# A change to a kernel

A Trainium2 kernel in raw Bass. Each change is traced through the code before it is run; then its result is given, and at the end why.

## The inputs

From the reference program:

~~~python
D_MODEL = 2048
BATCH = 1
SEQ = 256
DEPTH = 1
SSM_WIDTH = D_MODEL // 2
SSM_GROUP = 16
SSM_GROUPS = SSM_WIDTH // SSM_GROUP
SSM_STATE = 64
ATTN_WIDTH = D_MODEL - SSM_WIDTH
HEAD_DIM = 128
N_HEADS = ATTN_WIDTH // HEAD_DIM
DILATED_BRANCHES = ((128, 1), (512, 4), (2048, 16))
FFN_HIDDEN = ((8 * D_MODEL + 3 * 256 - 1) // (3 * 256)) * 256
IN_PROJ_WIDTH = SSM_WIDTH + 3 * ATTN_WIDTH
N_MOD = 6
DT_MIN = 1e-3
DT_MAX = 1e-1
NORM_EPS = 1e-6
MASK_VALUE = -1e30
DEPTH_2 = 2
GRID_W = 64
CTX_LEN = 256
ROPE_THETA = 10000.0
Q_BLOCK = 128
LN_EPS = 1e-6
RMS_EPS = 1e-6
A_HEADS = 8
A_Q_LORA = 768
A_KV_LORA = 512
A_NOPE = 128
A_ROPE = 64
A_V = 128
A_SCALE = (A_NOPE + A_ROPE) ** -0.5
B_HEADS = 8
B_KV_HEADS = 2
B_GROUP = B_HEADS // B_KV_HEADS
B_HEAD_DIM = 128
B_SCALE = B_HEAD_DIM ** -0.5
A_WIDTH = A_HEADS * A_V
B_WIDTH = B_HEADS * B_HEAD_DIM
ATTN_WIDTH_2 = A_WIDTH + B_WIDTH
C_EXPAND = 2
C_WIDTH = C_EXPAND * D_MODEL
C_GROUPS = 16
N_EVEN = (DEPTH_2 + 1) // 2
def setup_inputs(seed=0):
    out = dict(first_inputs(seed))
    for name, value in second_inputs(seed + 1).items():
        if name != "x":
            out[name + "_2"] = value
    return out
def setup_inputs(seed=0):
    import zlib
    import numpy as np
    out = dict(_drawn_inputs(seed))
    spreads = {}
    factors = {'norm1_w': 8.0,
     'ssm_a_re': 64.0,
     'ssm_a_im': 64.0,
     'ssm_log_dt': 64.0,
     'ssm_b_re': 64.0,
     'ssm_b_im': 64.0,
     'ssm_c_re': 64.0,
     'ssm_c_im': 64.0,
     'q_norm_w': 8.0,
     'k_norm_w': 8.0,
     'norm2_w': 8.0,
     'ctx_2': 8.0,
     'c_ctx_2': 5.682,
     'ada_b_2': 8.0,
     'ln_b_2': 4.135,
     'w_in_attn_2': 3.416,
     'wq_b_2': 8.0,
     'q_lora_norm_2': 8.0,
     'kv_lora_norm_2': 8.0,
     'wkv_b_2': 5.081,
     'q_norm_b_2': 24.734,
     'k_norm_b_2': 26.119,
     'w_out_attn_2': 3.517}
    for name, (base, spread) in spreads.items():
        noise = np.random.default_rng([zlib.crc32(name.encode()), seed]).standard_normal(out[name].shape)
        drawn = base * np.exp(spread * noise) if base else spread * noise
        out[name] = __import__('jax').numpy.asarray(drawn.astype(out[name].dtype))
    for name, factor in factors.items():
        out[name] = (out[name] * factor).astype(out[name].dtype)
    return out
~~~

## The kernel

This version passes the check below. Parts that the changes do not touch are left out, as marked.

~~~python
from contextlib import ExitStack
import numpy as np
import concourse.bass as bass
from concourse import mybir
P = 128
D = 2048
S = 256
TT = S // P
KT = D // P
CW = 512
F32 = mybir.dt.float32
F32R = mybir.dt.float32r
# ... lines 13 to 35 left out
U_AIN = U_CTX + 3 * UPC
# ... lines 37 to 39 left out
COLS = {}
_o = 0
for _n, _w in (("c", 16), ("c2", 16), ("cctx", 16), ("n1", 16), ("n2", 16), ("bada", 96), ("bada2", 96), ("qn", 1),
               ("kn", 1), ("ssmd", 8), ("ql", 6), ("kvl", 4), ("are", 32), ("aim", 32), ("ldt", 32), ("slope", 8)):
    COLS[_n] = slice(_o, _o + _w)
    _o += _w
NCOLS = _o
def at(n, per=0, i=None):
    return n if i is None else i * per + n
class Chain:
# ... lines 50 to 54 left out
    def wait(self):
        if self.i is None:
# ... lines 57 to 65 left out
def program(nc, dram, out):
    ctx = ExitStack()
    sem_names = {}
    def sem(name):
        if name not in sem_names:
            sem_names[name] = ctx.enter_context(nc.semaphore(name))
        return sem_names[name]
    def sb(stack, name, shape, dt=F32):
        return stack.enter_context(nc.sbuf_tensor(name, shape, dt))
    raw = sb(ctx, "raw", [P, RING, 2, CW])
    a1 = ExitStack()
    start_slots = sb(a1, "start_slots", [P, 8, 2 * CW])
    a1.close()
    whi = sb(ctx, "whi", [P, SPLITS, 2, CW], F32R)
# ... lines 80 to 86 stand in the diff
    a1.close()
    hh = sb(ctx, "hh", [P, KT, S], F32R)
    hl = sb(ctx, "hl", [P, KT, S], F32R)
    x = sb(ctx, "x", [P, TT, D])
    xacc = sb(ctx, "xacc", [P, TT, D])
    ident = sb(ctx, "ident", [P, P])
    ones = sb(ctx, "ones", [P, P])
    cols = sb(ctx, "cols", [P, NCOLS])
    cond = sb(ctx, "cond", [P, 48])
    modc = sb(ctx, "modc", [P, 192])
    modx = sb(ctx, "modx", [P, 32])
    mscalex = sb(ctx, "mscalex", [P, KT])
    mscale = sb(ctx, "mscale", [P, KT])
    stat = sb(ctx, "stat", [P, TT, 4, 6])
    mv = sb(ctx, "mv", [P, TT, 2])
    rstd = sb(ctx, "rstd", [P, TT, 1])
    ms = sb(ctx, "ms", [P, TT, 1])
    mhalf = sb(ctx, "mhalf", [P, 32])
    psum = ctx.enter_context(nc.psum_tensor("psum", [P, 8, CW], F32))
    h32 = sb(ctx, "h32", [P, 2, 2, S])
    aim2 = sb(ctx, "aim2", [P, 2, 2, PAIRS])
    msq = sb(ctx, "msq", [P, TT, 16])
    rqk = sb(ctx, "rqk", [P, TT, 16])
    neg = sb(ctx, "neg", [P, TT])
    den = sb(ctx, "den", [P, TT])
    rden = sb(ctx, "rden", [P, 2, TT])
    qcol = sb(ctx, "qcol", [P, 1])
    d4 = sb(ctx, "skip_columns", [P, PAIRS])
# ... lines 115 to 123 left out
    s_acc, s_red, s_mod = sem("ada_ops"), sem("ada_reduced"), sem("mod_ready")
    s_slot = [sem(f"ada_slot_landed{j}") for j in range(8)]
    s_zc, s_aused, s_condz, s_sel = sem("cond_windows_zero"), sem("ada_round_used"), sem("cond_windows_ready"), sem("select_ready")
    s_arow, s_atr, s_mcol = sem("ada_row"), sem("ada_row_turned"), sem("ada_columns")
    arow = h32[:].rearrange("p a b c -> p (a b c)")[:, 0:CW]
    block = ctx.enter_context(nc.Block())
    def w_rows(w, kt, kn):
        return w.rearrange("(k p) n -> p k n", p=P)[:, kt:kt + kn]
    def load(sp, u, src, w=CW, per=0, i=None):
        kn = src.shape[1]
        if i is not None or u >= RING:
            sp.wait_ge(s_lo, at(u - RING + 1, per, i))
        sp.dma_start(raw[:, u % RING, 0:kn, 0:w], src).then_inc(s_raw[u % RING], 16)
    def high(act, u, w=CW, kn=2, per=0, i=None):
        act.wait_ge(s_raw[u % RING], 16 * (u // RING + 1) + (16 if u >= U_AIN + UPC else 0))
        if i is not None or u >= SPLITS:
            act.wait_ge(s_mm, at(u - SPLITS + 1, per, i))
        nc.scalar.copy(whi[:, u % SPLITS, 0:kn, 0:w], raw[:, u % RING, 0:kn, 0:w]).then_inc(s_hi, 1)
    def low(dve, u, w=CW, kn=2, per=0, i=None):
        dve.wait_ge(s_hi, at(u + 1, per, i))
        if i is not None or u >= SPLITS:
# ... lines 145 to 147 left out
    def multiply(pe, u, tiles, kt, last_kt, w=CW, kn=2, per=0, i=None, first_kt=0):
        pe.wait_ge(s_lo, at(u + 1, per, i))
        for k in range(kn):
            for ah, al, t, bank in tiles:
                o = psum[:, bank, 0:w]
                a = slice(t * P, t * P + P)
# ... lines 154 to 168 left out
    def lat(b0):
        return [(hh, hl, t, b0 + t) for t in range(TT)]
    PE_PAIRS = (0, 1, 2, 3, 4, 5, 6, 7, 8, 9, 12, 13, 14)
    PE_SETS = ((0, 4, 1), (4, 2, 1), (6, 4, 1), (10, 3, 2))
# ... lines 173 to 205 left out
    def rounds_pe(pe, r0, r1):
        for r in range(r0, r1):
            n = r // 8
            st = next(k for k, (p0, np_, v) in enumerate(PE_SETS) if p0 <= n < p0 + np_)
            p0, np_, vectors = PE_SETS[st]
            if r == 8 * p0:
                if st == 0:
                    pe.wait_ge(s_condz, 4)
                elif SET_BANKS[st][0] == SET_BANKS[st - 1][1]:
                    pe.wait_ge(s_mcol, st)
                else:
                    pe.wait_ge(s_arow, st)
            pi = n - p0
            for e in range(2):
                _, landed, count = slot(2 * r + e)
                pe.wait_ge(landed, count)
            for half in range(2):
                for e in range(2):
                    kt, g = (2 * r + e) % 16, 2 * half + e
# ... lines 225 to 236 stand in the diff
    def set_turn_pe(pe, st):
        pe.wait_ge(s_arow, st + 1)
# ... lines 239 to 246 stand in the diff
                ins = nc.tensor.matmul(o[:, 4 * half + j], arow[:, j * P:(j + 1) * P], sel[:, half, 0:n],
                                       start=True, stop=True)
        ins.then_inc(s_atr, 1)
    def set_store_dve(dve, st):
        p0, np_, vectors = PE_SETS[st]
        c0, n = 8 * PE_PAIRS[p0], 8 * np_
# ... lines 253 to 259 stand in the diff
    def ada_src(q):
        if q < 24:
            w, c = dram["w_ada"][0], q
        elif q < 36:
            w, c = dram["ada_w_2"][0], q - 24
        else:
# ... lines 266 to 276 left out
    acc = powers[:].rearrange("p a b -> p (a b)")
    def ada_sum(dve, q, kt):
        g = pair_rank(q)
        if kt == 0 and g:
            dve.wait_ge(s_red, g)
        dve.wait_ge(s_slot[kt % 4], 16 * (SLOT_USES[1] + 4 * g + kt // 4 + 1))
        c0 = 0 if q < 24 else 16
        w, s = arawf[:, 1024 * (kt % 4):1024 * (kt % 4) + 1024], cond[:, c0 + kt:c0 + kt + 1]
        if kt == 0:
            ins = nc.vector.tensor_scalar(acc, w, s, None, ALU.mult)
        else:
# ... lines 288 to 298 stand in the diff
    def ada_store(dve, q):
        dve.wait_ge(s_red, pair_rank(q) + 1)
        bias = cols[:, COLS["bada"].start + 4 * q:COLS["bada"].start + 4 * q + 8]
        nc.vector.tensor_tensor(modc[:, 4 * q:4 * q + 8], psum[:, 6, 0:8], bias, ALU.add).then_inc(s_mod, 1)
    s_dual, s_dred = sem("two_vector_ops"), sem("two_vector_reduced")
    def dual_load(sp, kt):
# ... lines 305 to 307 left out
    def dual_sum(dve, kt):
# ... lines 309 to 312 left out
        for v in range(2):
            s = cond[:, 16 + 16 * v + kt:17 + 16 * v + kt]
            if kt == 0:
                ins = nc.vector.tensor_scalar(acc2[:, v], w, s, None, ALU.mult)
            else:
                ins = nc.vector.scalar_tensor_tensor(out=acc2[:, v], in0=w, scalar=s, in1=acc2[:, v],
                                                     op0=ALU.mult, op1=ALU.add)
# ... lines 320 to 336 stand in the diff
        for t in range(TT):
            for c in range(4):
                ch(nc.vector.bn_stats(stat[:, t, c], src[:, t, c * CW:(c + 1) * CW]))
        norm_rest_dve(dve, ch, k, src, xn, rms)
    def norm_rest_dve(dve, ch, k, src, xn, rms, beside=None):
        ch.wait()
# ... lines 343 to 356 left out
        for cs in (slice(0, CW), slice(CW, D)):
            for t in range(TT):
                if rms:
                    ins = nc.vector.tensor_scalar(xn[:, t, cs], src[:, t, cs], rstd[:, t], None, ALU.mult)
                else:
                    ins = nc.vector.tensor_scalar(xn[:, t, cs], src[:, t, cs], mv[:, t, 0:1], rstd[:, t],
# ... lines 363 to 367 left out
    def turn_pe(pe, k, xn, kn, r0=0, r1=8, banks=(4, 5)):
        pe.wait_ge(s_xn, 2 * kn + 1)
        for r in range(r0, r1):
# ... lines 371 to 374 left out
            for j in range(2):
                for t in range(TT):
                    kt = 2 * r + j
                    ins = nc.tensor.transpose(psum[:, banks[r % 2], j * S + t * P:j * S + t * P + P],
                                              xn[:, t, kt * P:(kt + 1) * P], ident[:])
# ... lines 380 to 401 left out
    def gate_dve(dve, k, col0, diag, r0=0, r1=4):
        for r in range(r0, r1):
# ... lines 404 to 406 left out
            for j in range(4):
                c = col0 + 4 * r + j
                ins = nc.vector.tensor_scalar(diag[:, r % 2, j * P:(j + 1) * P], ident[:], modc[:, c:c + 1], None,
                                              ALU.mult)
            ins.then_inc(s_diag, 1)
    def gate_pe(pe, k, diag, bank=6, r0=0, r1=4):
        for r in range(r0, r1):
# ... lines 414 to 417 left out
            nc.tensor.matmul(psum[:, bank], ones[:], diag[:, r % 2], start=True, stop=True).then_inc(s_grow, 1)
    def gate_act(act, k, row, bank=6, r0=0, r1=4):
        for r in range(r0, r1):
            act.wait_ge(s_grow, 4 * k + r + 1)
            nc.scalar.copy(row[:, r * CW:(r + 1) * CW], psum[:, bank]).then_inc(s_growc, 1)
# ... lines 423 to 465 left out
    s_mh, s_ones = sem("minus_half"), sem("ones")
    TWO_PI = 2.0 * np.pi
# ... lines 468 to 471 left out
    PI_IN = float(np.nextafter(np.float32(np.pi), np.float32(0)))
    def ssm_params_dve(dve, ch):
# ... lines 474 to 477 left out
        are, aim = cols[:, COLS["are"]], cols[:, COLS["aim"]]
        dt, lg, th, mag, kk, r, r2, cs, sn, nr, dn, zr, zi, t0, t1 = small[:15]
# ... lines 480 to 493 left out
        V.tensor_scalar(r2, r2, -1.0, float(np.pi / 2), ALU.mult, ALU.add).then_inc(s_arg, 1)
        dve.wait_ge(s_fun, 4)
        ar, ai = apow[:, 0, :, 0], apow[:, 1, :, 0]
        tt(ar, mag, cs, ALU.mult)
# ... lines 498 to 520 left out
        def double(pw, n):
            br, bi = (pw[:, q, :, n - 1:n].broadcast_to([P, PAIRS, n]) for q in range(2))
            pr, pi = pw[:, 0, :, 0:n], pw[:, 1, :, 0:n]
# ... lines 524 to 526 left out
            tt(tb, pi, bi, ALU.mult)
            tt(pw[:, 0, :, n:2 * n], ta, tb, ALU.subtract)
            tt(ta, pr, bi, ALU.mult)
            tt(tb, pi, br, ALU.mult)
# ... lines 531 to 542 left out
    def windows_dve(dve, ch):
        V = nc.vector
        for h in range(2):
            gs = slice(16 * h, 16 * h + 16)
# ... lines 547 to 556 left out
    def reads_dve(dve, ch):
# ... lines 558 to 560 left out
        for b in range(2):
            g = slice(16 * b, 16 * b + 16)
# ... lines 563 to 574 left out
    def ssm_params_act(act):
        act.wait_ge(s_const, 16)
        nc.scalar.activation(small[0], cols[:, COLS["ldt"]], ACT.Exp).then_inc(s_fun, 1)
# ... lines 578 to 596 left out
    def window_turn_pe(pe, g0, g1):
        pe.wait_ge(s_W, 1 + g0 // 8)
        for g in range(g0, g1):
            if g >= 4:
                pe.wait_ge(s_bt4, g - 3)
            for j in range(4):
                ins = nc.tensor.transpose(psum[:, g % 4, j * P:(j + 1) * P], W[:, j % 2, 2 * g + j // 2]
                                          .rearrange("p i c -> p (i c)"), ident[:])
# ... lines 605 to 627 left out
    def skip_act(act):
        for i in range(4):
            for pp in range(4):
                ins = nc.scalar.copy(d4[32 * i:32 * i + 32, pp::4], cols[32 * pp:32 * pp + 32, COLS["ssmd"]])
# ... lines 632 to 634 left out
    def u_turn_pe(pe, b):
# ... lines 636 to 640 left out
        for f in range(4):
            for t in range(TT):
                ft = 4 * b + f
                ins = nc.tensor.transpose(psum[:, 4 + f // 2, (f % 2) * S + t * P:(f % 2) * S + t * P + P],
                                          proj[:, t, ft * P:(ft + 1) * P], ident[:])
# ... lines 646 to 673 left out
    def scan(pool, ch, b):
        h = hs[:, b]
        hv = h.rearrange("p r g (c j) -> p r g c j", j=8)
        g = slice(16 * b, 16 * b + 16)
# ... lines 678 to 701 left out
        for ro, pi, ei, op in ((0, 0, 0, ALU.add), (0, 1, 1, ALU.subtract), (1, 0, 1, ALU.add), (1, 1, 0, ALU.add)):
            pw = pw4[:, pi, g, 0:7].unsqueeze(2).broadcast_to([P, 16, 7, 7])
# ... lines 704 to 706 left out
            if (ro, pi) == (1, 1):
# ... lines 708 to 747 left out
    def a1_square_act(act, qq, half):
        act.wait_ge(s_inev, 3 * half + qq + 3)
        if qq + 2 * half:
            act.wait_ge(s_sqr, qq + 2 * half)
        for t in range(TT):
            for h in range(4 * half, 4 * half + 4):
# ... lines 754 to 757 left out
    def a1_mean_dve(dve, half):
        dve.wait_ge(s_sqr, 2 * half + 2)
        v = msq[:].rearrange("p t (q h) -> p t q h", q=2)[:, :, :, 4 * half:4 * half + 4]
        nc.vector.tensor_scalar(v, v, 1.0 / HD, RMS_EPS, ALU.mult, ALU.add).then_inc(s_ms, 1)
    def a1_norms_pool(pool, half):
        pool.wait_ge(s_ms, half + 1)
        e = mhalf[:].rearrange("p (t q h) -> p t q h", t=TT, q=2)[:, :, :, 0:4]
        v, r = (a[:].rearrange("p t (q h) -> p t q h", q=2)[:, :, :, 4 * half:4 * half + 4] for a in (msq, rqk))
# ... lines 766 to 778 left out
    def a1_turn_pe(pe, h, i=None):
# ... lines 780 to 782 left out
        if i is not None or h >= 1:
            pe.wait_ge(s_qkT, at(h, 1, i))
        for qq in range(2):
            for t in range(TT):
                ins = nc.tensor.transpose(psum[:, 2, qq * S + t * P:qq * S + t * P + P], staged[:, t, qq], ident[:])
        ins.then_inc(s_qkt, 1)
    def a1_qkT_act(act, h, i=None):
        act.wait_ge(s_qc, 1)
        act.wait_ge(s_qkt, at(h + 1, 1, i))
        if i is not None or h >= 1:
            act.wait_ge(s_sc, at(h, 1, i))
        nc.scalar.activation(qkT[:, 0], psum[:, 2, 0:S], ACT.Copy, scale=qcol[:, 0:1])
        nc.scalar.activation(qkT[:, 1], psum[:, 2, S:2 * S], ACT.Copy, scale=cols[:, COLS["kn"]]).then_inc(s_qkT, 1)
    def a1_scores_pe(pe, h, i=None):
        pe.wait_ge(s_qkT, at(h + 1, 1, i))
        if i is not None or h >= 1:
# ... lines 799 to 803 left out
    def a1_max_dve(dve, ch, h, i=None):
        dve.wait_ge(s_sc, at(h + 1, 1, i))
        if i is not None or h >= 1:
            dve.wait_ge(s_pt, at(h, 1, i))
        sl = cols[:, bass.ds(at(COLS["slope"].start + h, 1, i), 1)]
# ... lines 809 to 814 left out
    def a1_exp_act(act, h, i=None):
        act.wait_ge(s_mx, at(h + 1, 1, i))
        for t in range(TT):
            ins = nc.scalar.activation(prob[:, t], prob[:, t], ACT.Exp, bias=neg[:, t:t + 1])
# ... lines 819 to 826 left out
    def a1_pturn_pe(pe, h, i=None):
# ... lines 828 to 830 left out
        if i is not None or h >= 1:
            pe.wait_ge(s_pT, at(h, 1, i))
        for kt in range(2):
            for t in range(TT):
                ins = nc.tensor.transpose(psum[:, 0, kt * S + t * P:kt * S + t * P + P],
                                          prob[:, t, kt * P:(kt + 1) * P], ident[:])
# ... lines 837 to 942 left out
    def pairs_dve(dve, u0, steps, evac=None, ch=None, ch_per=0, before_last=None):
        def step(i, first=False):
            for j in range(2 * UPC):
# ... lines 946 to 950 left out
                if i is None and j in (g, g + 1):
# ... lines 952 to 960 left out
    def pairs_pe(pe, u0, steps, s_ev, b0=0, beside=None):
        def step(i, first=False, beside=None):
            for j in range(2 * UPC):
# ... lines 964 to 966 left out
                multiply(pe, u0 + j, lat(b0 + 2 * c), 2 * (j % UPC), KT - 1, per=2 * UPC, i=i)
# ... lines 968 to 1189 left out
    def in_dve(dve, ch):
        for n in range(44):
            if n < 8:
                turn_dve(dve, 0, h32, mscale, modc[:, 0:16], n, n + 1)
# ... lines 1194 to 1258 left out
        dve.wait_ge(s_mcol, 2)
# ... lines 1260 to 1301 left out
    def gated(dve, ch, c, per, i, u0, dst, src, scale, s_ev, row, mixed_tmp, b0=0):
# ... lines 1303 to 1306 left out
        b = b0 + 2 * (c % 2)
        cs = bass.ds(at(c * CW, per * CW, i), CW)
        ch(nc.vector.tensor_tensor(mixed_tmp, psum[:, b:b + 2], row[:, cs].unsqueeze(1).broadcast_to([P, TT, CW]), ALU.mult))
        ch.wait()
        nc.vector.scalar_tensor_tensor(out=dst[:, :, cs], in0=src[:, :, cs], scalar=scale, in1=mixed_tmp,
                                       op0=ALU.mult, op1=ALU.add).then_inc(s_ev, 1)
        dve.wait_ge(s_ev, at(c + 1, per, i))
        for t in range(TT):
            ch(nc.vector.bn_stats(stat[:, t, at(c, per, i)], dst[:, t, cs]))
# ... lines 1316 to 1334 left out
    class Hidden:
        def __init__(self, name, u0, wg, wu, wd, gcol, ucol, steps, fourier):
            self.u0, self.wg, self.wu, self.wd, self.gcol, self.ucol = u0, wg, wu, wd, gcol, ucol
            self.steps, self.fourier = steps, fourier
# ... lines 1339 to 1347 left out
    def hidden_sp(sp, H, c, q=None, perq=0, lo=0):
        n = 24 if not isinstance(c, int) or c > 0 else 16
        before = (c - 1) * CW if isinstance(c, int) else sp.snap((c - 1) * CW)
        for j in range(n):
# ... lines 1352 to 1354 left out
            else:
                jj = j - 16
                rows = H.wd.rearrange("(k p) n -> k p n", p=P)[bass.ds(4 * (c - 1) + 2 * (jj % 2), 2)]
                src = rows.rearrange("k p n -> p k n")[:, :, (jj // 2) * CW:(jj // 2 + 1) * CW]
            load(sp, src=src, **H.unit(c, j))
            if not H.fourier and c == 0 and j == 15:
                sp.wait_ge(s_oev, 4)
            if H.fourier and c == 0 and j == 15:
                tables_sp(sp)
            if not H.fourier and c == 9 and j == 0:
                sp.wait_ge(s_acc, 16 * 8)
                sp.dma_start(actx, dram["ctx_2"][0].rearrange("(t p) n -> p t n", p=P)).then_inc(s_ctx, 16)
            if q is not None and j in ADA24:
                for kt in range(2 * ADA24.index(j), 2 * ADA24.index(j) + 2):
                    ada_load(sp, q, kt)
            if not H.fourier and 1 <= c <= 8:
# ... lines 1371 to 1415 left out
    def hidden_act(act, H, c):
        first = isinstance(c, int) and c == 0
        if first:
            turn_act(act, 4 if H.fourier else 1, h32, hh, 0, 4)
            high(act, **H.unit(c, 4))
        for j in range(4 if first else 0, 16 if first else 24):
            if not first:
                for r in range(2):
                    if j == PARTS_AT[H.fourier][r]:
                        hidden_high_act(act, H, c, r)
# ... lines 1426 to 1432 stand in the diff
                    gate_act(act, 1, row2, 7, r, r + 1)
            if not H.fourier and c == 10 and j in range(6, 21, 2):
                turn_act(act, 2, h32, ch_h, j // 2 - 3, j // 2 - 2)
            if H.fourier and c == 6 and j in (14, 16, 20, 22):
                r = (14, 16, 20, 22).index(j)
                gate_act(act, 3, row2, 7, r, r + 1)
            if H.fourier and j == 23:
# ... lines 1440 to 1442 left out
            if first and 5 <= j < 9:
                turn_act(act, 4 if H.fourier else 1, h32, hh, j - 1, j)
        if H.fourier and first:
# ... lines 1446 to 1452 left out
    def hidden_up_dve(dve, H, c):
        dve.wait_ge(s_mm, H.used(c, 15))
        later = not isinstance(c, int) or c >= 1
        if H.fourier:
# ... lines 1457 to 1487 left out
    def first_turn_dve(dve, H, r0, r1):
        if H.fourier:
            turn_dve(dve, 4, h32, mscale, modc[:, 144:160], r0, r1)
        else:
            turn_dve(dve, 1, h32, mscale, modc[:, 48:64], r0, r1)
    def hidden_dve(dve, H, c, q=None, perq=0, lo=0):
        first, second = (isinstance(c, int) and c == v for v in (0, 1))
        n = 16 if first else 24
        if first:
            first_turn_dve(dve, H, 0, 3)
            if H.fourier:
                low(dve, H.u0 + 3)
            first_turn_dve(dve, H, 3, 4)
        for j in range(4 if first else 0, n):
            if not first:
                for r in range(2):
                    if j == PARTS_AT[H.fourier][r]:
                        hidden_low_dve(dve, H, c, r)
                if second and j == 3 and not H.fourier:
                    hidden_up_dve(dve, H, 0)
                if not second and j in (1, 3):
                    hidden_add_dve(dve, H, c - 1, 2 + j // 2)
                if H.fourier and j == 7:
                    hidden_product_dve(dve, H, c - 1)
# ... lines 1512 to 1520 stand in the diff
                        gate_dve(dve, 1, 80, diag, 2 + (j - 15) // 2, 3 + (j - 15) // 2)
                    if j in (18, 19):
                        ctx_stats_dve(dve, chd[0], j - 18)
                    if j == 21:
                        ctx_norm_dve(dve, chd[0])
                if H.fourier and c == 6:
                    if j == 10:
# ... lines 1528 to 1530 left out
                if not H.fourier and c == 10 and j in range(4, 19, 2):
                    turn_dve(dve, 2, h32, mscalex, modx[:, 0:16], j // 2 - 2, j // 2 - 1, (7, 7))
                if second and j == 21:
                    dve.wait_ge(s_zero, 3 if H.fourier else 1)
# ... lines 1535 to 1537 left out
            if first and j < 8:
                first_turn_dve(dve, H, j, j + 1)
            if q is not None and j in ADA24:
                for kt in range(2 * ADA24.index(j), 2 * ADA24.index(j) + 2):
                    ada_sum(dve, q, kt)
            if not H.fourier and not first and c <= 8 and j in (18, 20):
# ... lines 1544 to 1550 stand in the diff
        for n in (2, 3):
            hidden_add_dve(dve, H, c - 1, n)
        hidden_product_dve(dve, H, c - 1)
        for r in range(2):
            hidden_low_dve(dve, H, c, r)
        for jj in range(8):
# ... lines 1557 to 1561 left out
    def hidden_tail_dve(dve, ch, H, n):
        cs = slice(n * CW, (n + 1) * CW)
        o = xacc[:, :, cs]
# ... lines 1565 to 1570 left out
        ch(nc.vector.tensor_tensor(o, o, row2[:, cs].unsqueeze(1).broadcast_to([P, TT, CW]), ALU.mult))
        ch.wait()
        ch(nc.vector.scalar_tensor_tensor(out=x[:, :, cs], in0=x[:, :, cs], scalar=ALPHA, in1=o, op0=ALU.mult, op1=ALU.add))
        ch.wait()
        for t in range(TT):
            ch(nc.vector.bn_stats(stat[:, t, n], x[:, t, cs]))
    def last_norm_dve(dve, ch):
# ... lines 1578 to 1587 left out
        for t in range(TT):
            for b in range(2):
                cs = slice(1024 * b, 1024 * b + 1024)
                nc.vector.scalar_tensor_tensor(out=x[:, t, cs], in0=x[:, t, cs], scalar=rstd[:, t], in1=lnb[:, cs],
                                               op0=ALU.mult, op1=ALU.add).then_inc(s_post, 1)
    def hidden_dft1_pe(pe, H, c):
# ... lines 1594 to 1596 left out
        for t in range(TT):
            for g in range(2):
                for half in range(2):
                    ins = nc.tensor.matmul(psum[:, 2 + t, g * S:(g + 1) * S],
                                           ub[:, g, half * S + t * P:half * S + t * P + P], dft[:, half],
                                           start=(half == 0), stop=(half == 1))
        ins.then_inc(H.f1, 1)
    def hidden_dft2_pe(pe, H, c):
# ... lines 1605 to 1607 left out
        for g in range(2):
            for half in range(2):
                o = psum[:, 2 + g, half * S:(half + 1) * S]
                for t in range(TT):
                    nc.tensor.matmul(o[:, 0:129], dfts[:, 2 * g + t, half * P:half * P + P], dft[:, t, 0:129],
                                     start=(t == 0), stop=(t == TT - 1))
                for t in range(TT):
                    ins = nc.tensor.matmul(o[:, 129:256], dfts[:, 2 * g + t, S + half * P:S + half * P + P], dft2[:, t, 1:128],
# ... lines 1616 to 1631 left out
    def hidden_pe(pe, H, c, q=None, perq=0, lo=0):
        first = isinstance(c, int) and c == 0
        later = not isinstance(c, int) or c >= 2
        k, kn = (4, 5) if H.fourier else (1, 1)
        if first:
            turn_pe(pe, k, xn, kn, 0, 4)
        for j in range(16 if first else 24):
# ... lines 1639 to 1652 left out
            if not first:
                if H.fourier and j == 3:
                    hidden_dft2_pe(pe, H, c - 1)
                if H.fourier and j == 19:
                    hidden_dft1_pe(pe, H, c)
            if not H.fourier and 1 <= c <= 8 and j in (5, 11, 17):
# ... lines 1659 to 1667 stand in the diff
            if H.fourier and c == 6 and j in (11, 13, 17, 19):
                r = (11, 13, 17, 19).index(j)
                gate_pe(pe, 3, diag, 7, r, r + 1)
            if not H.fourier and c == 10 and j in range(2, 17, 2):
# ... lines 1672 to 1677 stand in the diff
        c = H.steps
        if H.fourier:
            hidden_dft2_pe(pe, H, c - 1)
        for jj in range(8):
            hidden_down_pe(pe, H, c, jj, {"u": H.u0 + 24 * c - 8 + jj})
    ffn = Hidden("ffn", U_FFN, dram["w_ffn_gate"][0], dram["w_ffn_up"][0], dram["w_ffn_down"][0], 0, 0, FFN_CH, False)
    fou = Hidden("fourier", U_FOU, dram["w_in_fourier_2"][0], dram["w_in_fourier_2"][0], dram["w_out_fourier_2"][0],
# ... lines 1685 to 1692 left out
    acc2 = lng[:].rearrange("p (v n) -> p v n", v=2)
# ... lines 1694 to 1752 left out
    def ctx_norm_dve(dve, ch):
        ch(nc.vector.tensor_scalar(mscalex[:], modx[:, 16:32], 1.0, None, ALU.add))
# ... lines 1755 to 1804 left out
    def tail_dve(dve, ch, n):
        cs = slice(n * CW, (n + 1) * CW)
        o = xacc[:, :, cs]
# ... lines 1808 to 1810 left out
        nc.vector.tensor_tensor(o, o, row2[:, cs].unsqueeze(1).broadcast_to([P, TT, CW]), ALU.mult).then_inc(ffn.dv, 1)
        dve.wait_ge(ffn.dv, 4 * FFN_CH - 3 + n)
        ch(nc.vector.tensor_tensor(x[:, :, cs], x[:, :, cs], o, ALU.add))
        ch.wait()
        for t in range(TT):
            ch(nc.vector.bn_stats(stat[:, t, n], x[:, t, cs]))
    def ctx_dve(dve, ch):
# ... lines 1818 to 1822 left out
        for k in range(-8, 3 * UPC):
# ... lines 1824 to 1827 left out
            if k == 4:
                ch(nc.vector.tensor_scalar(mscale[:], modc[:, 112:128], 1.0, None, ALU.add))
                norm_rest_dve(dve, ch, 3, x, xn, False)
            if 11 <= k < 19:
                turn_dve(dve, 3, h32, mscale, modc[:, 96:112], k - 11, k - 10)
            low(dve, U_CTX + k, CTX[k // UPC][1] if k >= 0 else CW)
    AIN = ((0, 512, 0), (512, 320, 2), (768, 512, 4), (2368, 512, 0), (1344, 512, 2), (1856, 512, 4))
    def ain_sp(sp):
        w = dram["w_in_attn_2"][0]
        for a in range(6 * UPC):
            c, wd, b = AIN[a // UPC]
            u, rows = U_AIN + a, w_rows(w, 2 * (a % UPC), 2)
            if a // UPC == 1:
                load(sp, u, rows[:, :, c:c + S], S)
                sp.dma_start(raw[:, u % RING, :, S:S + ROPE], rows[:, :, 1280:1344]).then_inc(s_raw[u % RING], 16)
            else:
                load(sp, u, rows[:, :, c:c + wd], wd)
# ... lines 1845 to 1874 left out
    def z_stats_dve(dve, ch, g):
# ... lines 1876 to 1890 left out
        k = slice(0, 2) if g == 0 else slice(2, 6)
# ... lines 1892 to 1898 left out
    def z_mean_dve(dve, g):
        dve.wait_ge(s_sq, (1, 3)[g])
        k = slice(22, 30) if g == 0 else slice(6, 22)
# ... lines 1902 to 1937 left out
    def rope(ch, v, heads, n, table, tmp, done=None):
        V = nc.vector
        t = tmp[:, 0:heads * n].rearrange("p (h e) -> p h e", h=heads)
        cs = table[:, 0:n].unsqueeze(1).broadcast_to([P, heads, n])
# ... lines 1942 to 1946 left out
        ch(V.tensor_tensor(v, v, cs, ALU.mult))
        ch.wait()
        ins = V.tensor_tensor(v, v, t, ALU.add)
        ch(ins)
        ch.wait()
        if done is not None:
# ... lines 1953 to 1978 left out
    def z_pool(pool, g):
        k = (slice(0, 2), slice(2, 6), slice(22, 30), slice(6, 22))[g]
        pool.wait_ge(s_m2, g + 1)
        nc.gpsimd.tensor_tensor(r6[:, k], ms6[:, k], mhalf[:, 0:k.stop - k.start], ALU.pow).then_inc(s_r2, 1)
    def z_turn_pe(pe, r):
# ... lines 1984 to 1990 left out
        for j in range(4):
# ... lines 1992 to 1995 left out
            ins = nc.tensor.transpose(psum[:, 6 + r % 2, j * P:(j + 1) * P], src, ident[:])
        ins.then_inc(s_zt, 1)
    def z_turn_act(act, r):
        act.wait_ge(s_zt, r + 1)
        if r < 3:
            for j in range(2):
                c = COLS["ql"].start + 2 * r + j
                ins = nc.scalar.activation(cqTh[:, 2 * r + j], psum[:, 6 + r % 2, j * S:(j + 1) * S], ACT.Copy,
                                           scale=cols[:, c:c + 1])
        else:
            c = COLS["kvl"].start + r - 3
            ins = nc.scalar.activation(ckvTh[:, r - 3], psum[:, 6 + r % 2], ACT.Copy, scale=cols[:, c:c + 1])
        ins.then_inc(s_zh, 1)
    def z_turn_dve(dve, r):
        dve.wait_ge(s_zh, r + 1)
        for j in range(2 if r < 3 else 1):
            if r < 3:
                c, i0, o, h = (COLS["ql"].start + 2 * r + j, psum[:, 6 + r % 2, j * S:(j + 1) * S],
                               cqTl[:, 2 * r + j], cqTh[:, 2 * r + j])
            else:
                c, i0, o, h = COLS["kvl"].start + r - 3, psum[:, 6 + r % 2], ckvTl[:, r - 3], ckvTh[:, r - 3]
            ins = nc.vector.scalar_tensor_tensor(out=o, in0=i0, scalar=cols[:, c:c + 1], in1=h.bitcast(F32),
                                                 op0=ALU.mult, op1=ALU.subtract)
        ins.then_inc(s_zl, 1)
    def k_turn_pe(pe, r):
# ... lines 2021 to 2025 left out
        for j in range(2 if r == 0 else 4):
            if r == 0:
                ins = nc.tensor.transpose(psum[0:64, 6, j * P:(j + 1) * P], kpe[:, j], ident[:])
            else:
                ins = nc.tensor.transpose(psum[:, 8 - r, j * P:(j + 1) * P], kvb[:, j, (r - 1) * HD:r * HD], ident[:])
# ... lines 2031 to 2091 left out
    def head_turn_pe(pe, i, k):
# ... lines 2093 to 2100 left out
        for t in range(TT):
            if k < 2:
                nc.tensor.transpose(psum[:, 0, t * P:(t + 1) * P], qp[:, t, 192 * k:192 * k + 128], ident[:])
                ins = nc.tensor.transpose(psum[0:64, 0, S + t * P:S + (t + 1) * P], qp[:, t, 192 * k + 128:192 * k + 192],
                                          ident[:])
            else:
                h = head(i, k)
                ins = nc.tensor.transpose(psum[:, 0, t * P:(t + 1) * P], qb[:, t, h * HD:(h + 1) * HD], ident[:])
        if k < 2:
            for t in range(4):
                ins = nc.tensor.transpose(psum[:, 1, t * P:(t + 1) * P], kvp[:, t, 256 * k:256 * k + 128], ident[:])
        ins.then_inc(s_ta, 1)
    def head_scores_pe(pe, i, k):
# ... lines 2114 to 2117 left out
        for t in range(TT):
            a = slice(t * P, t * P + P)
# ... lines 2120 to 2125 left out
    def head_pturn_pe(pe, i, k):
# ... lines 2127 to 2131 left out
        for kt in range(4):
            for t in range(TT):
                o = (kt % 2) * S + t * P
                ins = nc.tensor.transpose(psum[:, 4 + kt // 2, o:o + P], prob2[:, t, kt * P:(kt + 1) * P], ident[:])
# ... lines 2136 to 2140 left out
        for kt in range(4):
# ... lines 2142 to 2186 left out
        ins = nc.scalar.copy(qT2[:, 0], psum[:, 0, 0:S])
# ... lines 2188 to 2191 left out
    def head_exp_act(act, i, k):
# ... lines 2193 to 2196 left out
        for t in range(TT):
            nc.scalar.activation(prob2[:, t], psum[:, 2 + t], ACT.Exp, bias=neg[:, t:t + 1],
# ... lines 2199 to 2275 left out
    def gate_mult_dve(dve, half):
        dve.wait_ge(s_ge, 2 * half + 2)
        dve.wait_ge(s_y2, 8 * half + 8)
        for b, y in enumerate((yA, qb)):
            v = y[:, :, CW * half:CW * half + CW]
# ... lines 2281 to 2372 left out
    def mid_norm_dve(dve, ch):
# ... lines 2374 to 2389 left out
        nc.vector.tensor_copy(neg[:, 0:1], cols[:, 0:1]).then_inc(s_xn, 2)
    def post_norm_dve(dve, ch, k, gain, bias):
# ... lines 2392 to 2396 left out
        for t in range(TT):
            ins = nc.vector.tensor_tensor(x[:, t], x[:, t], bias, ALU.add)
# ... lines 2399 to 2402 left out
    def rest_sp(sp):
# ... lines 2404 to 2417 left out
        pairs_sp(sp, U_AOUT + 2 * UPC, dram["w_out_attn_2"][0], 1, c0=2 * CW, order=KORD)
        fourier_steps(sp, lambda c, q, per, lo: hidden_sp(sp, fou, c, q, per, lo))
        hidden_end_sp(sp, fou)
        for t in range(TT):
            for b in range(2):
                sp.wait_ge(s_post, 3 + 2 * t + b)
                cs = slice(1024 * b, 1024 * b + 1024)
                sp.dma_start(out[0, t * P:(t + 1) * P, cs], x[:, t, cs]).then_inc(s_out, 16)
# ... lines 2426 to 2449 left out
    def rest_dve(dve, ch):
# ... lines 2451 to 2454 left out
        ch(nc.vector.tensor_scalar(mscale[:], modc[:, 160:176], 1.0, None, ALU.add))
# ... lines 2456 to 2473 left out
    def _(sp):
        sp.dma_start(cols[:], dram["cols"]).then_inc(s_const, 16)
        sp.dma_start(ident[:], dram["ident"]).then_inc(s_one, 16)
# ... lines 2477 to 2483 left out
        ffn_steps(sp, lambda c, q, per, lo: hidden_sp(sp, ffn, c, q, per, lo))
        hidden_end_sp(sp, ffn)
        rest_sp(sp)
    @block.gpsimd
    def _(pool):
# ... lines 2489 to 2494 stand in the diff
        nc.gpsimd.memset(kt4[:], 0.0).then_inc(s_ktz, 1)
        norm_pool(pool, 0)
        turn_pool(pool, 0, h32, hh, hl)
        scan(pool, ch, 0)
        a1_norms_pool(pool, 0)
# ... lines 2500 to 2507 left out
    def _(act):
        act.wait_ge(s_const, 16)
        nc.scalar.activation(cond[:], cols[:, 0:48], ACT.Silu).then_inc(s_sil, 1)
        act.wait_ge(s_zc, 1)
        for v, c in enumerate(("c", "c2")):
            nc.scalar.activation(condz[:, v, :, 3], cols[:, COLS[c]], ACT.Silu).then_inc(s_condz, 1)
        nc.scalar.activation(condz[:, 1, :, 7], cols[:, COLS["cctx"]], ACT.Silu).then_inc(s_condz, 2)
# ... lines 2515 to 2531 left out
    def _(dve):
        ch = Chain(dve, s_chd)
        chd.append(ch)
        dve.wait_ge(s_const, 16)
        dve.wait_ge(s_one, 16)
# ... lines 2537 to 2544 stand in the diff
        nc.vector.tensor_scalar(qcol[:], cols[:, COLS["qn"]], HD ** -0.5, None, ALU.mult).then_inc(s_qc, 1)
        windows_dve(dve, ch)
        norm_dve(dve, ch, 0, x, xn, True)
        reads_dve(dve, ch)
        set_store_dve(dve, 0)
        dve.wait_ge(s_mcol, 1)
        ch(nc.vector.scalar_tensor_tensor(out=mscale[:], in0=modc[:, 16:32], scalar=1.0, in1=cols[:, COLS["n1"]],
# ... lines 2552 to 2554 left out
        def before_ffn():
            set_store_dve(dve, 2)
            dve.wait_ge(s_mcol, 3)
            ch(nc.vector.scalar_tensor_tensor(out=mscale[:], in0=modc[:, 64:80], scalar=1.0, in1=cols[:, COLS["n2"]],
# ... lines 2559 to 2592 left out
    ctx.close()
# ... lines 2594 to 2596 left out
def shape_tables():
# ... lines 2598 to 2601 left out
    ang = 2 * np.pi * (np.outer(np.arange(S), np.arange(S)) % S) / S
    dft = np.concatenate([np.cos(ang), np.sin(ang)], 1) / 16
    out = {
        "dist": np.where(n > 0, d, 1e33).astype(np.float32), "count": n.astype(np.float32),
        "ident": np.eye(P, dtype=np.float32),
# ... lines 2607 to 2609 left out
    for name, rot in (("rope_a", 64), ("rope_b", 128)):
# ... lines 2611 to 2613 left out
        cs, sn = np.cos(a).astype(np.float32), np.sin(a).astype(np.float32)
        out[name] = np.concatenate([np.repeat(cs, 2, 1), np.stack([-sn, sn], 2).reshape(S, rot)], 1)
    return out
def kernel(**inputs):
# ... lines 2618 to 2630 left out
    parts = {
        "c": col(a["c"]), "c2": col(a["c_2"]), "cctx": col(a["c_ctx_2"]), "n1": col(a["norm1_w"]),
        "n2": col(a["norm2_w"]), "bada": col(a["b_ada"]), "bada2": col(a["ada_b_2"]), "qn": col(a["q_norm_w"]),
# ... lines 2634 to 2637 left out
    arrays = {
        "cols": np.concatenate([parts[k] for k in COLS], 1),
# ... lines 2640 to 2649 left out
    dram = {k: nc.dram_tensor("in_" + k, v.shape, F32, kind="ExternalInput").ap() for k, v in arrays.items()}
# ... lines 2651 to 2654 left out
~~~

## The check

Each version is built for the chip and then run in the instruction-level simulator with its race detector on. The run must end, and the outputs must be finite and agree with the reference within bounds. A version can fail by a data race, a semaphore race, a deadlock, NaN or inf, wrong values, a read of memory that it has not written, or a refusal by the build. The simulator fills memory that was never written with NaN and refuses most reads of bytes that still belong to an earlier tile.

## Change 1, to the kernel above

~~~diff
--- before.py
+++ after.py
@@ -80,7 +80,8 @@
     wlo = sb(ctx, "wlo", [P, SPLITS, 2, CW], F32R)
     araw = sb(ctx, "araw", [P, 4, 2, CW])
     condz = sb(ctx, "cond_windows", [P, 2, KT, 35])
-    sel = sb(ctx, "select", [P, 2, 8])
+    sel = sb(ctx, "select", [P, 2, 32])
+    onez = sb(ctx, "ones_window", [P, 63])
     powers = sb(ctx, "powers", [P, 2, CW])
     a1 = ExitStack()
     pre = sb(a1, "ssm_preparation", [P, 16 * CW])
@@ -225,12 +226,15 @@
                     ins = nc.tensor.matmul(psum[32 * g:32 * g + 32, SET_BANKS[st][0]],
                                            condz[:, vectors - 1, kt, 3 - pi:35 - pi],
                                            slot(2 * r + e)[0][:, half * CW:(half + 1) * CW], start=(pi == 0 and kt < 2),
-                                           stop=(pi == np_ - 1 and kt >= 14), tile_position=(0, 32 * g))
+                                           stop=(st < 3 and pi == np_ - 1 and kt >= 14), tile_position=(0, 32 * g))
             ins.then_inc(s_aused, 1)
     def set_rounds(st):
         return 8 * (PE_SETS[st][0] + PE_SETS[st][1])
     def set_row_act(act, st):
         act.wait_ge(s_aused, set_rounds(st))
+        if st == 3:
+            act.wait_ge(s_red, 8)
+            act.wait_ge(s_dred, 1)
         if st:
             act.wait_ge(s_atr, st)
         nc.scalar.copy(arow, psum[:, SET_BANKS[st][0]]).then_inc(s_arow, 1)
@@ -239,8 +243,8 @@
         pe.wait_ge(s_sel, 1)
         if st:
             pe.wait_ge(s_mcol, st)
-        np_, vectors = PE_SETS[st][1:]
-        n = 4 * (vectors - 1) + np_
+        np_ = PE_SETS[st][1]
+        n = 18 if st == 3 else np_
         o = psum[:, 7, 0:8 * n].rearrange("p (r c) -> p c r", c=8)
         for half in range(2):
             for j in range(4):
@@ -253,7 +257,11 @@
         bias = cols[:, COLS["bada"].start + c0:COLS["bada"].start + c0 + n]
         dve.wait_ge(s_atr, st + 1)
         if vectors == 2:
-            nc.vector.tensor_tensor(modx[:, 0:n], psum[:, 7, 32:32 + n], bias, ALU.add)
+            b0 = COLS["bada"].start
+            for o, row, k in ((modx[:, 0:n], 4, c0), (modx[:, 24:32], 17, 120), (modc[:, 80:96], 8, 80),
+                              (modc[:, 128:176], 10, 128), (modc[:, 120:128], 16, 120)):
+                w = o.shape[1]
+                nc.vector.tensor_tensor(o, psum[:, 7, 8 * row:8 * row + w], cols[:, b0 + k:b0 + k + w], ALU.add)
         nc.vector.tensor_tensor(modc[:, c0:c0 + n], psum[:, 7, 0:n], bias, ALU.add).then_inc(s_mcol, 1)
     def pair_rank(q):
         return (q - 20) // 2 if q < 24 else (q - 28) // 2
@@ -288,11 +296,22 @@
             dve.wait_ge(s_acc, 16 * g + kt)
             ins = nc.vector.scalar_tensor_tensor(out=acc, in0=w, scalar=s, in1=acc, op0=ALU.mult, op1=ALU.add)
         ins.then_inc(s_acc, 1)
+    def row_sum(pe, a, row, stop=False):
+        for half in range(2):
+            for e in range(2):
+                g, cs = 2 * half + e, slice(2 * P * e, 2 * P * e + 2 * P)
+                ins = nc.tensor.matmul(psum[32 * g:32 * g + 32, 7, cs], onez[:, 31 - row:63 - row],
+                                       a[:, half * CW + 2 * P * e:half * CW + 2 * P * e + 2 * P], start=False, stop=stop,
+                                       tile_position=(0, 32 * g))
+        return ins
     def ada_reduce(pe, q):
         g = pair_rank(q)
         pe.wait_ge(s_acc, 16 * (g + 1))
-        if g:
-            pe.wait_ge(s_mod, g)
+        if g < 8:
+            row_sum(pe, acc, 8 + g).then_inc(s_red, 1)
+            return
+        if g > 8:
+            pe.wait_ge(s_mod, g - 8)
         for j in range(8):
             ins = nc.tensor.matmul(psum[:, 6, j:j + 1], acc[:, j * P:(j + 1) * P], ones[:, 0:1], start=True, stop=True)
         ins.then_inc(s_red, 1)
@@ -320,17 +339,8 @@
         ins.then_inc(s_dual, 1)
     def dual_reduce(pe):
         pe.wait_ge(s_dual, 16)
-        pe.wait_ge(s_mod, 8)
-        for v in range(2):
-            for j in range(8):
-                ins = nc.tensor.matmul(psum[:, 6, 8 * v + j:8 * v + j + 1], acc2[:, v, j * P:(j + 1) * P], ones[:, 0:1],
-                                       start=True, stop=True)
-        ins.then_inc(s_dred, 1)
-    def dual_store(dve):
-        dve.wait_ge(s_dred, 1)
-        bias = cols[:, COLS["bada"].start + 120:COLS["bada"].start + 128]
-        nc.vector.tensor_tensor(modc[:, 120:128], psum[:, 6, 0:8], bias, ALU.add)
-        nc.vector.tensor_tensor(modx[:, 24:32], psum[:, 6, 8:16], bias, ALU.add)
+        row_sum(pe, acc2[:, 0], 16)
+        row_sum(pe, acc2[:, 1], 17, True).then_inc(s_dred, 1)
     s_st, s_rs, s_xn = sem("norm_stats"), sem("norm_rstd"), sem("normed")
     s_tp, s_h32, s_hh, s_hl = sem("turned"), sem("turned32"), sem("turned_high"), sem("turned_low")
     def norm_dve(dve, ch, k, src, xn, rms):
@@ -1426,7 +1436,7 @@
             if j == 11:
                 hidden_silu_act(act, H, c)
             if not H.fourier and c == 9:
-                if j == 2:
+                if j == 3:
                     set_row_act(act, 3)
                 if j in (14, 16, 20, 22):
                     r = (14, 16, 20, 22).index(j)
@@ -1512,9 +1522,8 @@
                 if j == 19:
                     hidden_up_dve(dve, H, c)
                 if not H.fourier and c == 9:
-                    if j == 8:
+                    if j == 9:
                         set_store_dve(dve, 3)
-                        dual_store(dve)
                     if j == 10:
                         gate_dve(dve, 1, 80, diag, 0, 2)
                     if j in (15, 17):
@@ -1544,7 +1553,7 @@
                 dual_sum(dve, 2 * (c - 1) + (j - 18) // 2)
         if H.fourier and first:
             hidden_up_dve(dve, H, 0)
-        if q is not None:
+        if q is not None and H.fourier:
             ada_store(dve, q)
     def hidden_end_dve(dve, ch, H):
         c = H.steps
@@ -1659,9 +1668,8 @@
                 r = R_FFN + 3 * (c - 1) + j // 6
                 rounds_pe(pe, r, r + 1)
             if not H.fourier and c == 9:
-                if j == 4:
+                if j == 5:
                     set_turn_pe(pe, 3)
-                    dual_reduce(pe)
                 if j in (11, 13, 17, 19):
                     r = (11, 13, 17, 19).index(j)
                     gate_pe(pe, 1, diag, 7, r, r + 1)
@@ -1672,6 +1680,8 @@
                 ctx_turn_pe(pe, j // 2 - 1)
             if q is not None and j == 19:
                 ada_reduce(pe, q)
+            if not H.fourier and c == 8 and j == 23:
+                dual_reduce(pe)
         if H.fourier and first:
             hidden_dft1_pe(pe, H, c)
     def hidden_end_pe(pe, H):
@@ -2489,6 +2499,9 @@
         ch = Chain(pool, s_chp)
         nc.gpsimd.memset(mhalf[:], -0.5).then_inc(s_mh, 1)
         nc.gpsimd.memset(sel[:], 0.0)
+        nc.gpsimd.memset(onez[:, 0:31], 0.0)
+        nc.gpsimd.memset(onez[:, 32:63], 0.0)
+        nc.gpsimd.memset(onez[:, 31:32], 1.0)
         nc.gpsimd.memset(condz[:], 0.0).then_inc(s_zc, 1)
         nc.gpsimd.memset(ones[:], 1.0).then_inc(s_ones, 1)
         pool.wait_ge(s_mh, 1)
@@ -2537,8 +2550,8 @@
         dve.wait_ge(s_zc, 1)
         for half in range(2):
             rows = slice(64 * half, 64 * half + 64)
-            ins = nc.vector.tensor_tensor(sel[rows, half], ident[rows, 64 * half:64 * half + 8],
-                                          ident[rows, 64 * half + 32:64 * half + 40], ALU.add)
+            ins = nc.vector.tensor_tensor(sel[rows, half], ident[rows, 64 * half:64 * half + 32],
+                                          ident[rows, 64 * half + 32:64 * half + 64], ALU.add)
         ins.then_inc(s_sel, 1)
         ssm_params_dve(dve, ch)
         dve.wait_ge(s_x, 16)
~~~

### Trace

1. The diff in order.
- `sel` widens to [P,2,32]; `onez` [P,63] is new.
- `rounds_pe` drops `stop` for set 3. `set_row_act(3)` gains waits on `s_red` 8 and `s_dred` 1.
- `set_turn_pe(3)` uses n = 18. `set_store_dve(3)` writes modx 0:24, modx 24:32, modc 80:96, 128:176, 120:128, then 96:120.
- `row_sum` is new and writes bank 7. `ada_reduce` uses it for ranks 0..7; `dual_reduce` uses it for rows 16 and 17. `dual_store` goes.
- ACT row moves to c=9 j=3, PE turn to j=5, DVE store to j=9. `ada_store` is only for Fourier. `dual_reduce` moves to c=8 j=23.
- Pool adds three memsets of `onez`; DVE builds the 32-wide `sel`.

2. New operands. `sel` grows by 192 bytes per partition and `onez` takes 252, so growth is small. Pool writes onez 0:31, 32:63 and 31:32, which is all 63 columns, before the `condz` memset that increments `s_zc`. ACT waits for `s_zc` before incrementing `s_condz`, and PE waits for `s_condz` 4 in its first round. Every byte of `onez` is written and ordered before `row_sum`. Pool touches only SBUF, and the matmuls take SBUF inputs with a PSUM output of 256 columns.

3. Does the one-hot window pick the right row? For row 8 the window is `onez[:, 23:55]`, and the one at 31 is its column 8. For row 17 it is 14:46, with the one at column 17. The extremes stay inside 63. With half=0,e=0 it writes quadrant 0, columns 0:256, from a[0:256]; half=0,e=1 writes quadrant 1, columns 256:512, from a[256:512]. Half 1 writes quadrants 2 and 3 from a[512:768] and a[768:1024]. All 1024 sums are covered once.

4. Do these rows start at zero? `condz` holds data at columns 3 and 7, so for pi=0..2 the window puts them in rows 0..2 and 4..6. The other rows receive zero products. The round with pi=0 and kt 0 or 1 has `start` in each quadrant and covers 512 columns. The PSUM page of the Trainium skill says `first_mm` clears the bank and quadrant's bits and a later matmul without it adds where the bit is set. Rounds begin at c=1 j=5, and `ada_reduce` comes at j=19. The value of `SET_BANKS[3][0]` is left out; the accumulation needs bank 7, and nothing printed contradicts it.

5. Turn and store. `sel` adds rows i and 32+i of one half. Row 8 has its first two blocks in quadrant 0 and the last two in quadrant 1, with zeros opposite, so the sum is right. n=18 occupies 144 columns of bank 7. PE_PAIRS 12,13,14 give columns 96:120. Ranks 0,1 are q=20,22, giving modc 80:96 from rows 8,9. Ranks 2..7 are q=32..42, giving 128:176 from rows 10..15. Row 16 is c2 and goes to 120:128; row 17 is the context vector and goes to modx 24:32. The values match. For sets 0..2, vectors is 1 and n stays np_.

6. Counts. `s_red` reaches 8 after rank 7; Fourier ranks 8 and 9 wait for `s_mod` only when g > 8, for the value 1, which rank 8's store supplies. ACT at c=9 j=3 waits for `s_dred`, raised at PE c=8 j=23 after DVE's sixteenth `dual_sum` at c=8 j=20. PE at c=9 j=5 then waits for `s_arow` 4, and DVE at j=9 for `s_atr` 4. No cycle shows. Other waits on `s_mod`, if any, are left out.

7. Reuse of `acc` and bank 7. `ada_sum` with kt=0 waits for `s_red` g, so the matmuls have read `acc`. ACT reads bank 7 after `s_aused`, `s_red` and `s_dred`; PE's turn waits for `s_arow`. DVE reads it at j=9 behind `s_atr`. The gate matmul into bank 7 at j=11 depends on the gate product that DVE issues after the store. These close.

8. Removed `ada_store` calls: who now writes what `gate_dve(dve, 1, 80, diag, 0, 2)` reads? It reads `modc[:, c:c+1]` for c=80..87. Before, these columns came from q=20, stored at an early step and ordered by `s_mod`, then PE's `pe.wait_ge(s_mod, g)`, then `s_red` back to DVE. Now they are the third write of `set_store_dve(3)` at c=9 j=9, and the gate follows at j=10 on the same engine. Is there a wait between them?

9. The store raises `s_mcol` to 4 on its last instruction. No printed line in the interval waits for 4. The other sets are followed by `dve.wait_ge(s_mcol, 1)`, `(s_mcol, 2)` and `(s_mcol, 3)` before DVE reads the same columns; the new read has no counterpart. Could `low` close it indirectly? It waits for `s_hi` of its unit, raised by ACT with no dependence on this store, and its reuse wait concerns `s_mm` of a unit SPLITS earlier. That unit was split before the store, so it carries no completion of it. Such a path would order a reader only several units later, which can serve `ctx_norm_dve` at j=21 but not j=10.

10. Does queue order alone suffice? The VectorE page of the Trainium skill says the drain does not make a same-engine read after write safe, and that a [P,1] scalar operand can be read stale. It also says one intervening op removed the effect on silicon, and here there are some. That is a measurement, not an ordering edge, and the kernel places waits even after several intervening `bn_stats`. Three lines at the head of `gate_dve` are left out; its printed arguments are shared by gates with different sources, and the diff adds nothing there.

11. Weighing. The arithmetic, row placement, bank reuse and semaphore counts hold on the printed lines. The exposed access is the DVE write of modc 80:96 at j=9 against the DVE scalar read of 80..87 at j=10, with no completion wait visible. The race detector is expected to report that first. The hidden gate lines and the unseen bank table leave the remaining doubt.

Verdict before the run: it fails with a data race (chance of passing: 35 in 100).

### Result

The version failed with a data race.

~~~text
RaceCondition: Single-core race (core 0)
READ(modc) without proper synchronization with prior op WRITE(modc) which is DVE instruction #860, but this READ is only synchronized with DVE instructions through #852.
Prior Instruction I-7965 : DVE TensorTensor out=[dt.float32@modc_set+80:[[192, 128], [1, 16]]] in=[dt.float32@psum_set+3648:[[4096, 128], [1, 16]], dt.float32@cols_set+160:[[396, 128], [1, 16]]] op=AluOpType.add 
Current Instruction I-7973 : DVE TensorScalarPtr wait:S[gate_spread]>=3 out=[dt.float32@h32_set:[[1024, 128], [1, 128]]] in=[dt.float32@ident_set:[[128, 128], [1, 128]], dt.float32@modc_set+80:[[192, 128], [1, 1]]] op0=AluOpType.mult reverse0=False op1=AluOpType.bypass reverse1=False apply_transpose=False is_tensor_scalar_addr=False is_scalar_tensor_tensor=False is_tensor_tensor_scan=False negate_second_output=False 
~~~

## Trying a fix

Steps 8 and 9 found this fault. WRITE #860 is the store of `modc[:, 80:96]`, from PSUM offset 3648 (7*512 + 64, bank 7 row 8). The READ at `modc_set+80` is `gate_dve`'s first scalar, synchronized only through #852; a wait for `s_mcol` 4 is missing.

~~~diff
--- before.py
+++ after.py
@@ -1526,4 +1526,5 @@
                         set_store_dve(dve, 3)
                     if j == 10:
+                        dve.wait_ge(s_mcol, 4)
                         gate_dve(dve, 1, 80, diag, 0, 2)
                     if j in (15, 17):
~~~

Set 3's last store raises `s_mcol` to 4, and DVE completes its instructions in order, so the wait covers all six stores. It also covers the later DVE reads of `modc` and of `modx` in `ctx_norm_dve`. The increment precedes the wait on DVE, so no deadlock arises. The remaining risk is a left-out wait for an old `s_mod` count, now raised only by the Fourier stores, or another hidden race. Chance of passing: 82 in 100.

The patched version passed the check.

The pass confirms that the added wait cures the fault and that no second fault was behind it in the simulator; the patched version was not run on a chip. It keeps the whole change and gives up only the freedom of DVE to start the gate at `j == 10` before the stores have completed. Other waits on `s_mod`, if any were left out of the print, did not stop the run. No printed place needs the same mend.

## Why change 1 failed

The deciding rule, shown by the message, is that DVE issue order alone does not order a write before a later DVE read; the read needs an explicit drain or a wait, direct or through other engines' semaphores, that covers the completion of that write or of a later one in the same queue. Before the change, `s_mod`, PE's wait on it and `s_red` led back to DVE long before the gate.

The Trainium skill's VectorE page measured that one intervening DVE op removes the stale read, and three further adds follow this write. By that measurement a chip would likely read the right value. On a chip: not run.

The trace in hindsight. The forecast of a data race was right. Steps 8 and 9 decided it, and they hold: the removed store carried the ordering, and nothing replaced it before the gate.

Step 9 guessed at the left-out wait lines of `low`, and its "That unit was split before the store" rests on an unprinted `SPLITS`. Step 10 left open the head of `gate_dve`; the message shows only a `gate_spread` wait on the read. Step 4 left open `SET_BANKS[3][0]`. The patched version shares that table and the row layout, so its pass supports bank 7 and the arithmetic of steps 3 to 5 in the simulator.

To carry over. When a change moves a DVE write or drops the semaphores that used to lead from it back to DVE, check that some wait or explicit drain still covers the completion of the new write before DVE reads its data. Such a wait may be on the write's own increment, on that of a later DVE compute instruction, or on another engine's increment that comes after that engine's wait on one of these.
